# A fourth weight-staging buffer in the mixer, fed through the spare-part list, with the gate row and update scratch moved into the spent gate tile

A Trainium2 kernel in Tile, reviewed for correctness before it was run.

## The reference

~~~python
import jax, jax.numpy as jnp
from jax import lax
import numpy as np
D_MODEL = 1024
BATCH = 1
SEQ = 256
DEPTH = 2
N_ATTN_HEADS = 8
ATTN_HEAD_DIM = 64
ATTN_WIDTH = N_ATTN_HEADS * ATTN_HEAD_DIM
MOBA_BLOCK = 256
MOBA_TOPK = 3
Q_CHUNK = 16
CONV_WIDTH = 512
CONV_K = 3
N_BRANCH = 2
SPLIT_SIZES = (ATTN_WIDTH, ATTN_WIDTH, ATTN_WIDTH, CONV_WIDTH, CONV_WIDTH, CONV_WIDTH, D_MODEL, D_MODEL)
IN_COLS = sum(SPLIT_SIZES)
SPLIT_POINTS = tuple(int(s) for s in np.cumsum(SPLIT_SIZES)[:-1])
PEER_HEADS = 8
PEER_NKEYS = 128
PEER_EXPERTS = PEER_NKEYS * PEER_NKEYS
PEER_DKEY = 256
PEER_HALF = PEER_DKEY // 2
PEER_TOPK = 16
PEER_TOK_CHUNK = 128
NORM_EPS = 1e-6
MASK_VALUE = -1e30
kernel_name = "hybrid_moba_shortconv_peer_adaln"
def rmsnorm(x, g):
    xf = x.astype(jnp.float32)
    y = xf * lax.rsqrt(jnp.mean(xf * xf, axis=-1, keepdims=True) + NORM_EPS)
    return (y * g.astype(jnp.float32)).astype(x.dtype)
def alibi_slopes(n):
    return jnp.asarray(np.array([2.0 ** (-8.0 * (h + 1) / n) for h in range(n)], dtype=np.float32))
def moba_attention(q, k, v, slopes):
    B, S, H, hd = q.shape
    nb = -(-S // MOBA_BLOCK)
    pad = nb * MOBA_BLOCK - S
    ksel = min(MOBA_TOPK, nb - 1)
    scale = hd ** -0.5
    q = q.transpose(0, 2, 1, 3)
    k = jnp.pad(k.transpose(0, 2, 1, 3), ((0, 0), (0, 0), (0, pad), (0, 0)))
    v = jnp.pad(v.transpose(0, 2, 1, 3), ((0, 0), (0, 0), (0, pad), (0, 0)))
    kb = k.reshape(B, H, nb, MOBA_BLOCK, hd)
    vb = v.reshape(B, H, nb, MOBA_BLOCK, hd)
    qblk = jnp.arange(S, dtype=jnp.int32) // MOBA_BLOCK
    nc = S // Q_CHUNK
    def chunks(a):
        return jnp.moveaxis(a.reshape(B, H, nc, Q_CHUNK, *a.shape[3:]), 2, 0)
    xs = {"q": chunks(q), "start": jnp.arange(nc, dtype=jnp.int32) * Q_CHUNK}
    if ksel > 0:
        kmean = jnp.mean(kb.astype(jnp.float32), axis=3)
        gate = jnp.einsum("bhtd,bhnd->bhtn", q.astype(jnp.float32), kmean)
        past = jnp.arange(nb, dtype=jnp.int32)[None, :] < qblk[:, None]
        gate = jnp.where(past, gate, MASK_VALUE)
        _, idx = lax.top_k(gate, ksel)
        valid = idx < qblk[:, None]
        xs["idx"] = chunks(idx)
        xs["valid"] = chunks(valid)
    bi = jnp.arange(B)[:, None, None, None]
    hi = jnp.arange(H)[None, :, None, None]
    offs = jnp.arange(MOBA_BLOCK, dtype=jnp.int32)
    def body(xc):
        qc = xc["q"]
        start = xc["start"]
        pos_q = start + jnp.arange(Q_CHUNK, dtype=jnp.int32)
        own = start // MOBA_BLOCK
        k_own = lax.dynamic_index_in_dim(kb, own, axis=2, keepdims=False)
        v_own = lax.dynamic_index_in_dim(vb, own, axis=2, keepdims=False)
        d_own = pos_q[:, None] - (own * MOBA_BLOCK + offs)[None, :]
        s_own = (jnp.einsum("bhtd,bhsd->bhts", qc, k_own).astype(jnp.float32) * scale
                 - slopes[:, None, None] * d_own.astype(jnp.float32))
        s_own = jnp.where(d_own >= 0, s_own, MASK_VALUE)
        if ksel == 0:
            p = jax.nn.softmax(s_own, axis=-1).astype(v.dtype)
            return jnp.einsum("bhts,bhsd->bhtd", p, v_own)
        idxc = xc["idx"]
        validc = xc["valid"]
        k_g = kb[bi, hi, idxc]
        v_g = vb[bi, hi, idxc]
        pos_sel = idxc[..., None] * MOBA_BLOCK + offs
        d_sel = pos_q[None, None, :, None, None] - pos_sel
        s_sel = (jnp.einsum("bhtd,bhtjsd->bhtjs", qc, k_g).astype(jnp.float32) * scale
                 - slopes[None, :, None, None, None] * d_sel.astype(jnp.float32))
        s_sel = jnp.where(validc[..., None], s_sel, MASK_VALUE)
        s_all = jnp.concatenate([s_sel.reshape(B, H, Q_CHUNK, ksel * MOBA_BLOCK), s_own], axis=-1)
        p = jax.nn.softmax(s_all, axis=-1).astype(v.dtype)
        p_sel = p[..., : ksel * MOBA_BLOCK].reshape(B, H, Q_CHUNK, ksel, MOBA_BLOCK)
        p_own = p[..., ksel * MOBA_BLOCK:]
        return (jnp.einsum("bhts,bhsd->bhtd", p_own, v_own)
                + jnp.einsum("bhtjs,bhtjsd->bhtd", p_sel, v_g))
    out = lax.map(body, xs)
    return out.transpose(1, 0, 3, 2, 4).reshape(B, S, H * hd)
def gated_short_conv(b_gate, c_gate, h, w_conv):
    z = c_gate * h
    y = lax.conv_general_dilated(z, w_conv[:, None, :], window_strides=(1,),
                                 padding=[(CONV_K - 1, 0)],
                                 dimension_numbers=("NWC", "WIO", "NWC"),
                                 feature_group_count=CONV_WIDTH)
    return b_gate * y
def peer(h, w_query, sub_keys, expert_u, expert_v):
    B, S, D = h.shape
    T = B * S
    hf = h.reshape(T, D)
    q = (hf @ w_query).reshape(T, PEER_HEADS, 2, PEER_HALF)
    scores = jnp.einsum("thpd,hpnd->thpn", q, sub_keys).astype(jnp.float32)
    top_v, top_i = lax.top_k(scores, PEER_TOPK)
    cand_v = top_v[:, :, 0, :, None] + top_v[:, :, 1, None, :]
    cand_i = top_i[:, :, 0, :, None] * PEER_NKEYS + top_i[:, :, 1, None, :]
    cand_v = cand_v.reshape(T, PEER_HEADS, PEER_TOPK * PEER_TOPK)
    cand_i = cand_i.reshape(T, PEER_HEADS, PEER_TOPK * PEER_TOPK)
    best_v, best_pos = lax.top_k(cand_v, PEER_TOPK)
    expert_idx = jnp.take_along_axis(cand_i, best_pos, axis=-1)
    gates = jax.nn.softmax(best_v, axis=-1).astype(h.dtype)
    nc = T // PEER_TOK_CHUNK
    xs = {"h": hf.reshape(nc, PEER_TOK_CHUNK, D),
          "idx": expert_idx.reshape(nc, PEER_TOK_CHUNK, PEER_HEADS, PEER_TOPK),
          "g": gates.reshape(nc, PEER_TOK_CHUNK, PEER_HEADS, PEER_TOPK)}
    def body(xc):
        u = jnp.take(expert_u, xc["idx"], axis=0)
        vv = jnp.take(expert_v, xc["idx"], axis=0)
        a = jax.nn.gelu(jnp.einsum("td,thkd->thk", xc["h"], u))
        return jnp.einsum("thk,thkd->td", xc["g"] * a, vv)
    return lax.map(body, xs).reshape(B, S, D)
def setup_inputs(seed: int = 0) -> dict:
    key = jax.random.key(seed)
    ks = jax.random.split(key, 16)
    L, D = DEPTH, D_MODEL
    def nrm(k, shape, s):
        return jax.random.normal(k, shape, jnp.float32) * s
    return {
        "x": nrm(ks[0], (BATCH, SEQ, D), 1.0),
        "c": nrm(ks[1], (BATCH, D), 1.0),
        "norm1_g": 1.0 + nrm(ks[2], (L, D), 0.02),
        "norm2_g": 1.0 + nrm(ks[3], (L, D), 0.02),
        "w_ada": nrm(ks[4], (L, D, 6 * D), 0.5 * D ** -0.5),
        "b_ada": nrm(ks[5], (L, 6 * D), 0.02),
        "w_in": nrm(ks[6], (L, D, IN_COLS), D ** -0.5),
        "conv_w": nrm(ks[7], (L, CONV_K, CONV_WIDTH), CONV_K ** -0.5),
        "w_attn_proj": nrm(ks[8], (L, ATTN_WIDTH, D), ATTN_WIDTH ** -0.5),
        "w_conv_proj": nrm(ks[9], (L, CONV_WIDTH, D), CONV_WIDTH ** -0.5),
        "w_out": nrm(ks[10], (L, D, D), D ** -0.5),
        "w_query": nrm(ks[11], (L, D, PEER_HEADS * PEER_DKEY), D ** -0.5),
        "sub_keys": nrm(ks[12], (L, PEER_HEADS, 2, PEER_NKEYS, PEER_HALF), PEER_HALF ** -0.5),
        "expert_u": nrm(ks[13], (L, PEER_EXPERTS, D), D ** -0.5),
        "expert_v": nrm(ks[14], (L, PEER_EXPERTS, D), PEER_HEADS ** -0.5),
        "final_g": 1.0 + nrm(ks[15], (D,), 0.02),
    }
def reference(x, c, norm1_g, norm2_g, w_ada, b_ada, w_in, conv_w, w_attn_proj, w_conv_proj,
              w_out, w_query, sub_keys, expert_u, expert_v, final_g):
    B, S, D = x.shape
    slopes = alibi_slopes(N_ATTN_HEADS)
    for l in range(DEPTH):
        ada = (c @ w_ada[l] + b_ada[l])[:, None, :]
        sh1, sc1, g1, sh2, sc2, g2 = jnp.split(ada, 6, axis=-1)
        h = rmsnorm(x, norm1_g[l]) * (1.0 + sc1) + sh1
        proj = h @ w_in[l]
        q, k, v, b_gate, c_gate, hc, gate_a, gate_c = jnp.split(proj, SPLIT_POINTS, axis=-1)
        ya = moba_attention(q.reshape(B, S, N_ATTN_HEADS, ATTN_HEAD_DIM),
                            k.reshape(B, S, N_ATTN_HEADS, ATTN_HEAD_DIM),
                            v.reshape(B, S, N_ATTN_HEADS, ATTN_HEAD_DIM), slopes)
        yc = gated_short_conv(b_gate, c_gate, hc, conv_w[l])
        merged = (jax.nn.sigmoid(gate_a) * (ya @ w_attn_proj[l])
                  + jax.nn.sigmoid(gate_c) * (yc @ w_conv_proj[l]))
        x = x + g1 * (merged @ w_out[l])
        h = rmsnorm(x, norm2_g[l]) * (1.0 + sc2) + sh2
        x = x + g2 * peer(h, w_query[l], sub_keys[l], expert_u[l], expert_v[l])
    return rmsnorm(x, final_g)
_drawn_inputs = setup_inputs
def setup_inputs(seed=0):
    import zlib
    import numpy as np
    out = dict(_drawn_inputs(seed))
    spreads = {}
    factors = {}
    for name, (base, spread) in spreads.items():
        noise = np.random.default_rng([zlib.crc32(name.encode()), seed]).standard_normal(out[name].shape)
        drawn = base * np.exp(spread * noise) if base else spread * noise
        out[name] = __import__('jax').numpy.asarray(drawn.astype(out[name].dtype))
    for name, factor in factors.items():
        out[name] = (out[name] * factor).astype(out[name].dtype)
    return out
~~~

## The kernel before

This version passed the check below.

Parts that the change does not touch are left out, as marked.

~~~python
from collections import deque
from contextlib import ExitStack
import concourse.bass as bass
import concourse.tile as tile
from concourse import mybir
from concourse._compat import with_exitstack
F32 = mybir.dt.float32
F32R = mybir.dt.float32r
BF = mybir.dt.bfloat16
F16 = mybir.dt.float16
U32 = mybir.dt.uint32
AF = mybir.ActivationFunctionType
OP = mybir.AluOpType
AX = mybir.AxisListType
DEPTH, S, D = 2, 256, 1024
NT = S // 128
KD = D // 128
NH, HD = 8, 64
EPS = 1e-6
BIG = 3.0e32
LOW = -3.0e38
TB = 4
NE = 128
LAST = 122
NROWS, MORE = 8, (1, 3)
GROUPS = ("U0", "U1", "V0", "U2", "V1", "U3", "V2", "V3")
AHEAD = 2
NRAW, NRAW0 = 3, 5
NFIRST = (6, 2)
START = "cuuccvcuccvcc"
LAGS = (4, 3, 2, 1, 0)
WAIT = (4, 0)
WARM = (3, 6, 6)
LEAD = 4
POOL_START, POOL_MIX, POOL_PROJ = 0.5, (0.6, 0.4), 0.34
# ... lines 36 to 38 left out
def body(ctx: ExitStack, tc: tile.TileContext, d: dict, out: bass.AP):
    nc = tc.nc
    V, A, G, T = nc.vector, nc.scalar, nc.gpsimd, nc.tensor
    cst = ctx.enter_context(tc.tile_pool(name="cst", bufs=1))
    strm = ctx.enter_context(tc.tile_pool(name="strm", bufs=3))
    work = ctx.enter_context(tc.tile_pool(name="work", bufs=1))
    split = {}
    def open_split():
        split["stack"] = ExitStack()
        split["w"] = split["stack"].enter_context(tc.tile_pool(name="split", bufs=1))
    def open_h():
        split["h"] = split["stack"].enter_context(tc.tile_pool(name="hid", bufs=1))
    open_split()
    open_h()
    psum = ctx.enter_context(tc.tile_pool(name="psum", bufs=1, space=bass.MemoryType.PSUM))
    ctx.enter_context(tc.manual_schedule())
    def mm_ps(shape):
        return psum.tile(shape, F32, name="mm", bufs=2)
    def w_ps(shape):
        return psum.tile(shape, F32, name="wp", bufs=2)
    def y_ps(shape):
        return psum.tile(shape, F32, name="yp", bufs=4)
# ... lines 61 to 67 left out
    def ada_rows(l, r, k):
        a = d["w_adag"][l, r].rearrange("(k p) c -> k p c", p=128)
        return (("row", l, r, k), [(slice(0, 2), a[k:k + 2].rearrange("u p c -> p u c"))])
    def weave(main, extra, first=0):
        extra = deque(extra)
        res, n, m = [], len(extra), len(main) - first
        for i, g in enumerate(main):
            res.append(g)
            while extra and (n - len(extra)) * m < (i + 1 - first) * n:
                res.append(extra.popleft())
        assert not extra
        return res
    def take_groups():
        g = list(groups)
        groups.clear()
        return g
    stream = []
    for l in range(DEPTH):
# ... lines 86 to 96 left out
        if l == 0:
            cols = [ada_pair(0, 0, m) for m in range(KD)]
            parts = {"c": cols, "u": a[:n // 2], "v": a[n // 2:n // 2 + 2]}
            a = a[n // 2 + 2:]
            start = [parts[ch].pop(0) for ch in START]
            assert not any(parts.values())
            ex = [ada_pair(0, 2, m) for m in range(KD)] + ex
        else:
            ex = [ada_pair(l, 2, m) for m in range(KD)] + ex
        pairs("out", d["w_out"][l].rearrange("(k p) c -> k p c", p=128), 8)
# ... lines 107 to 109 left out
        if l == 0:
            a = start + weave(a, ex)
        else:
            a = weave(a, ex, 4)
        stream += a
        pairs("query", d["w_query"][l], 16)
        stream += take_groups()
        u_ap = d["expert_u"][l]
        v_ap = d["expert_v"][l].rearrange("(i j) c -> j i c", j=128)
        for kind, src in (("U", u_ap), ("V", v_ap)):
            for u in range(0, NE, 2):
                groups.append((kind, [(slice(0, 2), src[u:u + 2].rearrange("u p c -> p u c"))]))
        stream += take_groups()
    state = {"dma": 0, "unit": 0, "out": 0, "out0": 0, "v": 0}
    raws = {}
    place = {}
    for i, g in enumerate(stream):
        if g[0] in ("query", "U"):
            place[i] = place.get(i - 1, -9) + 1
    spare = []
    spare_of = {}
    def spare_part(i):
        if i in place:
            for j, (last, _) in enumerate(spare):
                if place[i] <= last:
                    spare_of[i] = spare.pop(j)
                    return spare_of[i][1]
        return None
    def give_back(part):
        spare.append(part)
        spare.sort(key=lambda p: p[0])
    in_step = {"on": False, "n": 0, "marks": cst.tile([1, DEPTH * NE // 2], F32, name="marks")}
    early = ExitStack()
    first = early.enter_context(tc.tile_pool(name="first", bufs=1))
    def load_ahead():
        while state["dma"] < len(stream):
            kind, parts = stream[state["dma"]]
            if state["dma"] < len(START):
                if state["out0"] == NRAW0:
                    return
                t = first.tile([128, 2, D], F32, name="raw0", bufs=NRAW0)
                state["out0"] += 1
            elif (t := spare_part(state["dma"])) is not None:
                pass
            elif state["out"] < NRAW:
                t = strm.tile([128, 2, D], F32, name="raw", bufs=NRAW)
                state["out"] += 1
            else:
                return
            if kind == "V" and in_step["on"]:
                mark = in_step["marks"][0:1, in_step["n"]:in_step["n"] + 1]
                in_step["n"] += 1
                V.memset(mark, 0.0)
                nc.sync.dma_start(mark, d["c"][:, 0:1])
            for s, ap in parts:
                nc.sync.dma_start(t[:, s], ap)
            raws[state["dma"]] = t
            state["dma"] += 1
    xt = cst.tile([128, NT, D], F32, name="xt")
    cbc = cst.tile([128, D], F32, name="cbc")
    xh = first.tile([128, KD, S], F32, name="xh")
    crow = xh[:, 0:4].rearrange("p k s -> p (k s)")
    V.memset(crow, 0.0)
    nc.sync.dma_start(crow[0:1], d["c"])
    for t in range(NT):
        nc.sync.dma_start(xt[:, t], d["x"][t * 128:(t + 1) * 128])
    ss = cst.tile([128, 16], F32, name="ss")
    eps = cst.tile([128, 1], F32, name="eps")
    V.memset(eps, EPS)
    A.activation(ss[:, 15:16], eps, AF.Sqrt)
    bcol = cst.tile([128, DEPTH, 4, KD], F32, name="bcol")
    nc.scalar.dma_start(bcol, d["b_ada"])
    ngc = cst.tile([128, DEPTH, 2, KD], F32, name="ngc")
    nc.scalar.dma_start(ngc, d["norm_g"])
    ccol = cst.tile([128, KD], F32, name="ccol")
    nc.scalar.dma_start(ccol, d["c_col"])
    cw = cst.tile([128, DEPTH, 4, 3], F32, name="cw")
    nc.scalar.dma_start(cw, d["conv_w"])
    load_ahead()
    ones = cst.tile([128, 128], F32, name="ones")
    V.memset(ones, 1.0)
# ... lines 191 to 193 left out
    dist = first.tile([128, 384], F32, name="dist")
    distances(dist)
    ident = cst.tile([128, 128], F32, name="ident")
    V.tensor_scalar(ident, dist[:, :128], 0.0, None, op0=OP.is_equal)
    iot = cst.tile([128, 512], BF, name="iot")
    G.iota(iot, pattern=[[1, 512]], base=0, channel_multiplier=0, allow_small_or_imprecise_dtypes=True)
    iotf = cst.tile([128, 128], F32, name="iotf")
    G.iota(iotf, pattern=[[1, 128]], base=0, channel_multiplier=0, allow_small_or_imprecise_dtypes=True)
    io16 = cst.tile([128, 16], BF, name="io16")
# ... lines 203 to 207 left out
    adac = cst.tile([128, DEPTH, 4, KD], F32, name="adac")
    acol = cst.tile([128, DEPTH, 2, KD], F32, name="acol")
    later = []
    def after(n, fn):
        later.append([n, fn])
    def tick():
        due = [x for x in later if x[0] <= 0]
        for x in due:
            later.remove(x)
            x[1]()
        for x in later:
            x[0] -= 1
    acc_of = {}
    def gate_begin(l, r):
        acc = work.tile([128, D], F32, name=f"acc{r}")
        G.memset(acc, 0.0)
        nc.gpsimd.dma_start(acc[0:1], d["b_gate"][l, r:r + 1])
        acc_of[l, r] = acc
    def gate_row(pool, l, r):
        acc = acc_of.pop((l, r))
        g = pool.tile([128, D], F32, name="row")
        for q in range(2):
            ps = w_ps([128, 512])
            T.matmul(ps, ones, acc[:, q * 512:(q + 1) * 512], start=True, stop=True)
            A.activation(g[:, q * 512:(q + 1) * 512], ps, AF.Copy)
        return g
    def ada_unit(kind, o, raw):
        what, l, r, k = kind
        if what == "row":
            acc = acc_of[l, r]
            V.scalar_tensor_tensor(acc, raw, ccol[:, k + o:k + o + 1], acc, op0=OP.mult, op1=OP.add)
            return
        col = adac[:, l, r + o, k:k + 1]
        V.scalar_tensor_tensor(raw, raw, 1.0, cbc, op0=OP.mult, op1=OP.mult, accum_out=col)
        if o == 1:
            V.tensor_tensor(adac[:, l, r:r + 2, k], adac[:, l, r:r + 2, k], bcol[:, l, r:r + 2, k], op=OP.add)
# ... lines 244 to 253 left out
            pol["acc"] -= 1.0
            return G
        return V
    def next_unit():
        i = state["unit"]
        if i >= 2 * len(stream):
            return False
        g, o = divmod(i, 2)
        kind = stream[g][0]
        if kind in ("query", "U", "V"):
            return False
        raw = raws[g][:, o]
        state["unit"] += 1
        if o == 1:
            raws.pop(g)
            state["out0" if g < len(START) else "out"] -= 1
        if isinstance(kind, tuple):
            ada_unit(kind, o, raw)
            load_ahead()
            return True
        state["v"] += kind == "v"
        if g < len(START) and (kind == "qk" or state["v"] == 3):
            h = first.tile([128, D], F32R, name="wh0", bufs=NFIRST[0] + 1)
            lo = first.tile([128, D], F32R, name="wl0", bufs=NFIRST[0] + 1)
        else:
            src = split["w"]
            if more["pool"] is not None:
                src = (split["w"],) * 3 + (more["pool"],) * 2
                src = src[more["n"] % 5]
                more["n"] += 1
            h = src.tile([128, D], F32R, name="wh", bufs=3 if src is split["w"] else 2)
            lo = src.tile([128, D], F32R, name="wl", bufs=3 if src is split["w"] else 2)
        A.activation(h, raw, AF.Copy)
        ready.append((kind, h, lo))
        if o == 1:
            load_ahead()
        l_engine().tensor_tensor(lo, raw, f(h), op=OP.subtract)
        return True
    def dense(kind):
        while isinstance(stream[state["unit"] // 2][0], tuple):
            next_unit()
        g = state["unit"] // 2
        assert stream[g][0] == kind and state["unit"] % 2 == 0
        return raws[g]
    def dense_done():
        g = state["unit"] // 2
        raws.pop(g)
        state["unit"] += 2
        if g in spare_of:
            give_back(spare_of.pop(g))
        else:
            state["out"] -= 1
        load_ahead()
    bg = deque()
    credit = [0.0]
    def fill(budget):
        credit[0] = min(credit[0] + budget, 4000.0)
        while bg and credit[0] > 0:
            cost = next(bg[0], -1)
            if cost is None:
                return
            if cost < 0:
                bg.popleft()
            else:
                credit[0] -= cost
    def unit(kind):
        n = AHEAD + (2 if more["pool"] is not None and kind != "out" else 0)
        while len(ready) < n + 1 and next_unit():
            pass
        return take(kind)
    def take(kind):
        k, h, lo = ready.popleft()
        assert k == kind, (k, kind)
        return h, lo
    def step(ps, h, lo, mh, ml, k, first, last):
        c = slice(k * 128, (k + 1) * 128)
        T.matmul(ps, h[:, c], mh[:, k], start=first, stop=False)
        T.matmul(ps, h[:, c], ml[:, k], start=False, stop=False)
        T.matmul(ps, lo[:, c], mh[:, k], start=False, stop=last)
    def still(ps, h, lo, mh, ml, nk):
        for k in range(nk):
            step(ps, h, lo, mh, ml, k, k == 0, k == nk - 1)
    def warm_sqrt():
        A.activation(ss[:, 15:16], eps, AF.Sqrt)
    def square(pool, t, q, e=None):
        s = pool.tile([128, 512], BF, name="sq", bufs=2)
        x, a = xt[:, t, q * 512:(q + 1) * 512], ss[:, 2 * t + q:2 * t + q + 1]
        if e is None:
            A.activation(s, x, AF.Square, scale=D ** -0.5, accum_out=a)
        else:
            e.scalar_tensor_tensor(s, x, 1.0 / D, x, op0=OP.mult, op1=OP.mult, accum_out=a)
    def turned(xps, t, q):
        for k in range(4 * q, 4 * q + 4):
            T.transpose(xps[k // 2][:, k % 2, t * 128:(t + 1) * 128], xt[:, t, k * 128:(k + 1) * 128], ident)
    def keep_warm(n):
        if n:
            ps = y_ps([128, 512])
            for _ in range(n):
                T.matmul(ps, iot[:, :128], iot, start=True, stop=True)
    def turned_ps():
        return [mm_ps([128, 2, S]) for _ in range(2)] + [w_ps([128, 2, S]) for _ in range(2)]
    def finish(pool, ys, row, kind, last):
        ws = [unit(kind), take(kind)]
        for t in range(NT):
            for i, (sh, sl) in enumerate(last):
                across(ys, sh, sl, *ws[i], False, i == 1, [t])
            if t:
                while len(ready) < 2 and next_unit():
                    pass
            update(pool, ys, row, t, None, range(NT)[-1])
        return turn_x()
    def update(pool, ys, row, t, xg_fg, last_t, ops=()):
        for q in range(2):
            tmp = pool.tile([128, 512], F32, name="tmp", bufs=2)
            c = slice(q * 512, (q + 1) * 512)
            V.tensor_tensor(tmp, ys[2 * t + q], row[:, c], op=OP.mult)
            for _ in range(2):
                if ops:
                    ops.popleft()()
            V.tensor_tensor(xt[:, t, c], xt[:, t, c], tmp, op=OP.add)
            if ops:
                ops.popleft()()
            square(pool, t, q)
            if xg_fg is not None:
                xg, fg = xg_fg
                e = V if t == last_t and q else G
                e.tensor_tensor(xg[:, t, c], xt[:, t, c], fg[:, c], op=OP.mult)
    def turn_x(order=(0, 1)):
        xps = turned_ps()
        for t in order:
            for q in range(2):
                if t == order[1] and q:
                    keep_warm(WARM[0])
                turned(xps, t, q)
        keep_warm(WARM[1])
        return xps
    def scale(xg, t, y, *engines):
        for q, e in enumerate(engines):
            c = slice(q * 512, (q + 1) * 512)
            if e is A:
                A.activation(xg[:, t, c], xg[:, t, c], AF.Copy, scale=y)
            else:
                e.tensor_scalar(xg[:, t, c], xg[:, t, c], y, None, op0=OP.mult)
        nc.sync.dma_start(out[t * 128:(t + 1) * 128], xg[:, t])
# ... lines 398 to 406 left out
    def rstd():
        y, ops = rstd_ops(0, NT)
        for i, op in enumerate(ops):
            op()
            if i == 1:
                while 1 < len(ready) < 3 and next_unit():
                    pass
        return y
    def rms_row(between=lambda: None):
        dg = work.tile([128, NT, 128], F32, name="dg")
        y = rstd()
        for t in range(NT):
            if t:
                A.activation(dg[:, t], ident, AF.Copy, scale=y[:, t:t + 1])
            else:
                V.tensor_scalar(dg[:, t], ident, y[:, t:t + 1], None, op0=OP.mult)
        ps = y_ps([128, S])
        for t in range(NT):
            T.matmul(ps[:, t * 128:(t + 1) * 128], ones, dg[:, t], start=True, stop=True)
        between()
# ... lines 427 to 429 left out
    def first_norm(xps):
# ... lines 431 to 433 left out
        hh = split["h"].tile([128, KD, S], F32R, name="hh")
        hl = split["h"].tile([128, KD, S], F32R, name="hl")
        n = NFIRST[0]
        ws, reach, nv = [], [], 0
        pss = [(y_ps if i < 4 else mm_ps)([128, S]) for i in range(n)]
        vp = [w_ps([128, 512]) for _ in range(NT)]
        k = 0
        def shift(k):
            a, b = acol[:, 0, 0, k:k + 1], adac[:, 0, 0, k:k + 1]
            z = work.tile([128, S], F32, name="hf", bufs=4)
            A.activation(hh[:, k], xh[:, k], AF.Identity, bias=b, scale=a)
            A.activation(z, xh[:, k], AF.Identity, bias=b, scale=a)
            (V if k == KD - 1 else G).tensor_tensor(hl[:, k], z, f(hh[:, k]), op=OP.subtract)
        def products(nu, nk):
            new = [(i, x) for i in range(nu) for x in range(reach[i], nk)]
# ... lines 449 to 456 left out
        todo = []
        while k < KD or len(ws) < n:
            for fn in todo:
                fn()
            todo = []
            next_unit()
            if ready and ready[0][0] == "qk":
                ws.append(take("qk"))
                reach.append(0)
            while k < KD and (0, 0, k) in done:
                shift(k)
                k += 1
            todo.append(lambda a=len(ws), b=k: products(a, b))
            while ready and ready[0][0] == "v" and k >= 2 * nv + 2:
                todo.append(lambda w=take("v"), u=nv: v_unit(vp, hh, hl, *w, u))
                nv += 1
# ... lines 473 to 480 left out
    def v_unit(vp, hh, hl, h, lo, u):
        for kk in range(2):
            k = 2 * u + kk
            for t in range(NT):
                ts = slice(t * 128, (t + 1) * 128)
                c = slice(kk * 512, (kk + 1) * 512)
# ... lines 487 to 489 left out
    def norm(l, w, kind, xps):
        rr = rms_row()
        keep_warm(WARM[2])
        hh = split["h"].tile([128, KD, S], F32R, name="hh")
        hl = split["h"].tile([128, KD, S], F32R, name="hl")
        ws, pss = [], []
        def products(k, low):
            if not ws:
                while len(ready) < 2:
                    next_unit()
                ws.extend(take(kind) for _ in range(2))
                pss.extend(y_ps([128, S]) for _ in range(2))
            c = slice(k * 128, (k + 1) * 128)
            for (h, lo), ps in zip(ws, pss):
                if low:
                    T.matmul(ps, h[:, c], hl[:, k], start=False, stop=(k == KD - 1))
                else:
                    T.matmul(ps, h[:, c], hh[:, k], start=(k == 0), stop=False)
                    T.matmul(ps, lo[:, c], hh[:, k], start=False, stop=False)
        def shift(k):
            z = work.tile([128, S], F32, name="hf", bufs=4)
            V.scalar_tensor_tensor(z, xps[k // 2][:, k % 2], acol[:, l, w, k:k + 1], rr, op0=OP.mult, op1=OP.mult)
            b = adac[:, l, 2 * w, k:k + 1]
            if k == 0:
                V.tensor_scalar(hh[:, k], z, b, None, op0=OP.add)
            else:
                A.activation(hh[:, k], z, AF.Identity, bias=b)
                if k % 2:
# ... lines 518 to 520 left out
        for k in range(KD):
            while len(zs) < LEAD and k + len(zs) < KD:
                zs.append(shift(k + len(zs)))
            z, b = zs.popleft()
            if k % 2:
                G.tensor_tensor(hl[:, k], z, f(hh[:, k]), op=OP.subtract)
            else:
                V.scalar_tensor_tensor(hl[:, k], z, b, f(hh[:, k]), op0=OP.add, op1=OP.subtract)
            products(k, False)
# ... lines 530 to 533 left out
    def norm_full(l, xps, hf):
        rr = rms_row()
        keep_warm(WARM[2])
        raw = dense("query")
        pss = [y_ps([128, S]) for _ in range(2)]
        for k in range(KD):
            z = work.tile([128, S], F32, name="hf", bufs=4)
            V.scalar_tensor_tensor(z, xps[k // 2][:, k % 2], acol[:, l, 1, k:k + 1], rr, op0=OP.mult, op1=OP.mult)
            A.activation(hf[:, k], z, AF.Identity, bias=adac[:, l, 2, k:k + 1])
            for x in range(2):
                T.matmul(pss[x], raw[:, x, k * 128:(k + 1) * 128], hf[:, k], start=(k == 0), stop=(k == KD - 1))
        dense_done()
        return pss
    def mixer(pool, l, hh, hl, pss, vp=None):
        more["pool"], more["n"] = pool, 0
        qT = pool.tile([128, 4, S], F32, name="qT")
        kT = pool.tile([128, 4, S], F32, name="kT")
        def qk_done(b, ps):
            if b % 2:
                A.activation(kT[:, b // 2], ps, AF.Copy)
            else:
                A.activation(qT[:, b // 2], ps, AF.Copy, scale=HD ** -0.5)
        n = len(pss)
        for b in range(n):
            qk_done(b, pss[b])
        dist = pool.tile([128, 384], F32, name="dist")
        distances(dist)
        for t in range(NT):
            c = dist[:, t * 128:128 + t * 256]
            G.affine_select(c, c, pattern=[[-1, 128 * (t + 1)]], compare_op=OP.is_ge, fill=BIG,
                            base=128 * t, channel_multiplier=1)
        yah = pool.tile([128, 4, S], F32R, name="yah")
        yal = pool.tile([128, 4, S], F32R, name="yal")
        P, PT, PV = {}, {}, {}
        both = ((0, slice(0, 128)), (1, slice(128, 384)))
        def scores(n):
# ... lines 570 to 574 left out
            p = pool.tile([128, 384], F32, name="p", bufs=5)
            st = pool.tile([128, 6], F32, name="st", bufs=5)
            P[n] = (p, st)
            V.scalar_tensor_tensor(p, dist, -2.0 ** -(n + 1), ps, op0=OP.mult, op1=OP.add)
            for t, c in both:
                V.tensor_reduce(st[:, t:t + 1], p[:, c], axis=AX.X, op=OP.max, negate=True)
        def exps(n):
            p, st = P[n]
# ... lines 583 to 589 left out
        def turn(n):
# ... lines 591 to 593 left out
            PT[n] = pool.tile([128, 384], F32, name="pt", bufs=2)
            A.activation(PT[n], ps, AF.Copy)
            P.pop(n)
        def values(n):
            b, o = divmod(n, 2)
# ... lines 599 to 603 left out
            T.matmul(ps[:, 128:], vt[:, 1, c], PT[n][:, 256:], start=False, stop=True)
            PT.pop(n)
            if o == 1:
                A.activation(yah[:, b], PV[b], AF.Copy)
# ... lines 608 to 614 left out
        vt = pool.tile([128, NT, 512], F32, name="vt")
        if vp is None:
            vp = [w_ps([128, 512]) for _ in range(NT)]
            for u in range(4):
                v_unit(vp, hh, hl, *unit("v"), u)
                tick()
        for t in range(NT):
            A.activation(vt[:, t], vp[t], AF.Copy)
        for b in range(n, 8):
# ... lines 624 to 629 left out
        ych = pool.tile([128, 4, S], F32R, name="ych")
        ycl = pool.tile([128, 4, S], F32R, name="ycl")
        zt = pool.tile([128, 4, S + 2], F32, name="zt")
        V.memset(zt[:, :, 0:2], 0.0)
        bt, ct = None, None
        for i in range(12):
# ... lines 636 to 640 left out
            if kind == 0:
                bt = pool.tile([128, S], F32, name="bt", bufs=2)
                A.activation(bt, ps, AF.Copy)
            elif kind == 1:
                ct = pool.tile([128, S], F32, name="ct", bufs=1)
                A.activation(ct, ps, AF.Copy)
            else:
                V.tensor_tensor(zt[:, b, 2:], ps, ct, op=OP.mult)
                yc = pool.tile([128, S], F32, name="yc", bufs=2)
# ... lines 650 to 658 left out
        gt = pool.tile([128, 16, S], F32, name="gt")
        for i in range(16):
# ... lines 661 to 663 left out
            still(ps, h, lo, hh, hl, KD)
            A.activation(gt[:, i], ps, AF.Sigmoid)
            tick()
        pol["pool"] = POOL_PROJ
        mh = pool.tile([128, KD, S], F32R, name="mh")
        ml = pool.tile([128, KD, S], F32R, name="ml")
        for u in range(4):
            pr = []
            for yh, yl in ((yah, yal), (ych, ycl)):
                h, lo = unit("proj")
                ps = mm_ps([128, 2, S]) if yh is yah else w_ps([128, 2, S])
                for m in range(2):
                    still(ps[:, m], h[:, m * 512:(m + 1) * 512], lo[:, m * 512:(m + 1) * 512], yh, yl, 4)
                pr.append(ps)
                tick()
            s = slice(2 * u, 2 * u + 2)
            t1, t2 = gt[:, s], gt[:, 8 + 2 * u:10 + 2 * u]
            V.tensor_tensor(t1, pr[0], t1, op=OP.mult)
            V.tensor_tensor(t2, pr[1], t2, op=OP.mult)
            V.tensor_tensor(t1, t1, t2, op=OP.add)
            A.activation(mh[:, s], t1, AF.Copy)
            V.tensor_tensor(ml[:, s], t1, f(mh[:, s]), op=OP.subtract)
        load_keys(l, 0)
        load_keys(l, 4)
        row = None
        ys = [y_ps([128, 512]) for _ in range(4)]
        for k in range(KD - 2):
            h, lo = unit("out")
            if k == 4:
                row = gate_row(pool, l, 0)
                warm_sqrt()
            across(ys, mh[:, k], ml[:, k], h, lo, k == 0, False)
            tick()
        pol["pool"] = 1.0
        more["pool"] = None
        return finish(pool, ys, row, "out", [(mh[:, k], ml[:, k]) for k in (KD - 2, KD - 1)])
    def across(ys, sh, sl, h, lo, first, last, ts=range(NT)):
        for t in ts:
            ts = slice(t * 128, (t + 1) * 128)
            for q in range(2):
                c = slice(q * 512, (q + 1) * 512)
                T.matmul(ys[2 * t + q], sh[:, ts], h[:, c], start=first, stop=False)
                T.matmul(ys[2 * t + q], sh[:, ts], lo[:, c], start=False, stop=False)
                T.matmul(ys[2 * t + q], sl[:, ts], h[:, c], start=False, stop=last)
    def route(pool, t, q, s4, sel, l, idx, whole):
        tv = pool.tile([128, 4, 16], F32, name="tv", bufs=2)
        ti = pool.tile([128, 4, 16], U32, name="ti", bufs=2)
        for i in range(4):
            while i == 2 and not whole():
                yield None
            s = s4[:, i]
            V.max(tv[:, i, 0:8], s)
            V.max_index(ti[:, i, 0:8], tv[:, i, 0:8], s)
            V.match_replace(s, tv[:, i, 0:8], s, LOW)
            V.max(tv[:, i, 8:16], s)
            V.max_index(ti[:, i, 8:16], tv[:, i, 8:16], s)
            yield 1700
        tf = pool.tile([128, 4, 16], BF, name="tf", bufs=2)
# ... lines 722 to 727 left out
        bv = pool.tile([128, 2, 16], F32, name="bv", bufs=2)
        bp = pool.tile([128, 2, 16], U32, name="bp", bufs=2)
        for n in range(2):
            s = cand[:, n].rearrange("p a b -> p (a b)")
            V.max(bv[:, n, 0:8], s)
            V.max_index(bp[:, n, 0:8], bv[:, n, 0:8], s)
            V.match_replace(s, bv[:, n, 0:8], s, LOW)
            V.max(bv[:, n, 8:16], s)
            V.max_index(bp[:, n, 8:16], bv[:, n, 8:16], s)
            yield 2300
# ... lines 738 to 741 left out
        pos = pool.tile([128, 2, 32], U32, name="pos", bufs=2)
# ... lines 743 to 745 left out
        posf = pool.tile([128, 2, 32], BF, name="posf", bufs=2)
# ... lines 747 to 749 left out
        for x in range(2):
            oh = pool.tile([128, 2, 16, 16], BF, name="oh")
# ... lines 752 to 757 left out
        if idx is not None:
            e = pool.tile([128, 32], F32, name="ei", bufs=2)
# ... lines 760 to 763 left out
    def shares(pool, sel, heads):
        n = heads.stop - heads.start
        g = sel[:, 2, 16 * heads.start:16 * heads.stop].rearrange("p (n k) -> p n k", n=n)
        sm = pool.tile([128, 8], F32, name="sm", bufs=2)
# ... lines 768 to 770 left out
    def factors(sel, iT, jT, gT):
        for i, o in enumerate((iT, jT, gT)):
            ps = w_ps([128, 128])
            T.transpose(ps, sel[:, i], ident)
            if i:
                V.tensor_copy(o, ps)
            else:
                V.tensor_scalar(o, ps, -1.0, None, op0=OP.mult)
    keys = deque()
    def load_keys(l, n):
        keys.append(work.tile([128, 4, 128], F32, name="sk", bufs=2))
        nc.scalar.dma_start(keys[-1], d["sub_keys"][l][:, n:n + 4])
    def query(l, hf, pss, pool, got, step):
        pend = None
        banks, s4s = {}, {}
        def score(n, qs):
            if n % 2 == 0:
                for t in range(NT):
                    banks[t] = w_ps([128, 2, 128])
            if n % 4 == 0:
                banks["k"] = keys.popleft()
            for t in range(NT):
                T.matmul(banks[t][:, n % 2], qs[:, t * 128:(t + 1) * 128], banks["k"][:, n % 4],
                         start=True, stop=True)
            if n % 2:
                for t in (1, 0):
                    if n % 4 == 1:
                        s4s[t] = pool.tile([128, 4, 128], F32, name=f"sc{t}", bufs=4 - 2 * t)
                    A.activation(s4s[t][:, n % 4 - 1:n % 4 + 1], banks[t], AF.Copy)
                    got(t, n // 4, s4s[t], n % 4 == 3)
        for n in range(16):
# ... lines 802 to 810 left out
            qs = pool.tile([128, S], F32, name="qs", bufs=2)
# ... lines 812 to 820 left out
    def experts(es, xp, rp, low, halves, pairs, hot, l, hf, pss):
        sel = [xp.tile([128, 3, 128], F32, name=f"sel{t}") for t in range(NT)]
        idx = xp.tile([128, 128], U32, name="idx")
        av = xp.tile([128, 128], F32, name="av")
        cv = xp.tile([128, 128], F32, name="cv")
        y1 = xp.tile([128, D], F32, name="y1")
        h1 = xp.tile([128, D], F32, name="h1")
        iT = xp.tile([128, 128], F32, name="iT")
        jT = xp.tile([128, 128], F32, name="jT")
        gT = xp.tile([128, 128], F32, name="gT")
# ... lines 831 to 879 left out
        def route_all():
# ... lines 881 to 895 left out
            yield 1500
        def got(t, q, s4, last):
            scores[t, q] = s4
            if last:
                whole.add((t, q))
        def step(n):
            fill(3600 if n < 9 else 2400)
            issue()
            if n >= 9:
# ... lines 905 to 936 left out
        for e in range(0, NE, 4):
            ps = mm_ps([128, 4, 128])
            for u in range(0, 4, 2):
                raw = dense("U")
                for x in range(2):
# ... lines 942 to 944 left out
                    if bg:
                        fill(1350)
                    elif e >= 64:
                        i = e + u + x
                        while done[0] < 34 and done[0] * (NE - begun[0]) < 35 * (i + 1 - begun[0]):
                            next(weighing, None)
                            done[0] += 1
# ... lines 952 to 956 left out
            A.activation(halves[e // 64][:, e % 64:e % 64 + 4], ps, AF.Gelu_apprx_tanh)
        spare.clear()
        for _ in weighing:
            pass
        weighing = weigh(1)
        ys.extend(y_ps([128, 512]) for _ in range(2))
        ys.extend(y1[:, q * 512:(q + 1) * 512] for q in range(2))
        row = fg = None
        left = len(tasks) + len(flying)
        in_step["on"] = True
        xg = None
        def finish_block(t, last_t):
            update(tail, ys, row, t, xg, last_t)
            if xg:
                y, ops = rstd_ops(t, t + 1)
                for op in ops:
                    op()
                scale(xg[0], t, y, V, A)
        for e in range(0, NE, 2):
            if e == 64:
                for _ in weighing:
                    pass
                low.close()
                if l + 1 < DEPTH:
                    open_split()
                tail = es.enter_context(tc.tile_pool(name="tail", bufs=1))
                free.extend(tail.tile([128, D], F32, name=f"rows{i}") for i in range(MORE[l]))
                if l + 1 == DEPTH:
                    fg = tail.tile([128, D], F32, name="fg")
                    nc.scalar.dma_start(fg, bass.AP(tensor=d["final_g"].tensor, offset=d["final_g"].offset,
                                                    ap=[[0, 128], [1, D]]))
            if e == 112:
                row = gate_row(tail, l, 1)
                if fg is not None:
                    xg = tail.tile([128, NT, D], F32, name="xg"), fg
            if e == 120:
                warm_sqrt()
            raw = dense("V")
            for x in range(2):
                i = e + x
                for q in range(2):
                    T.matmul(ys[q], halves[i // 64][:, i % 64], raw[:, x, q * 512:(q + 1) * 512],
                             start=(i == 0), stop=(i == NE - 1))
                if x:
                    next(weighing, None)
                while len(tasks) + len(flying) > left * (1 - (i + 1) / LAST):
                    if not flying:
                        break
                    use()
# ... lines 1006 to 1008 left out
            if e == LAST:
                assert not flying
                finish_block(1, 0)
        pol["pool"] = 1.0
        finish_block(0, 0)
        if not xg:
            while len(ready) < 2 and next_unit():
                pass
        xps = None if xg else turn_x((1, 0))
        es.close()
        return xps
    for t in range(NT):
        for q in range(2):
            square(first, t, q)
    xps = turned_ps()
    for t in range(NT):
        for q in range(2):
            turned(xps, t, q)
    pol["pool"] = POOL_START
    for l in range(DEPTH):
        if l:
            open_h()
        h = norm(l, 0, "qk", xps) if l else first_norm(xps)
        gate_begin(l, 0)
        gate_begin(l, 1)
        early.close()
        pol["pool"] = POOL_MIX[l]
        with ExitStack() as es:
            xps = mixer(es.enter_context(tc.tile_pool(name="mix", bufs=1)), l, *h)
        es = ExitStack()
        xp = es.enter_context(tc.tile_pool(name="exp", bufs=1, side="right"))
        hf = xp.tile([128, KD, S], F32, name="hfull")
        split["stack"].close()
        rp = es.enter_context(tc.tile_pool(name="route", bufs=1, side="right"))
        low = ExitStack()
        halves = [stack.enter_context(tc.tile_pool(name=f"act{n}", bufs=1, side="right", reuse_waits="tile"))
                  .tile([128, 64, 128], F32, name=f"a{n}") for n, stack in (("h", es), ("l", low))][::-1]
        for b in range(8):
            part = halves[b // 4][:, b % 4 * 16:b % 4 * 16 + 16].rearrange("p j t -> p (j t)")
            give_back((8 * b + 1, part.rearrange("p (u c) -> p u c", u=2)))
        pairs = [xp.tile([128, 2, D], F32, name=f"rows{i}") for i in range(NROWS // 2)]
        for t in pairs:
            give_back((-5, t))
        hot = xp.tile([128, 9, 256], F32, name="hot")
        give_back((29, hot[:, :8].rearrange("p a b -> p (a b)").rearrange("p (u c) -> p u c", u=2)))
        load_ahead()
        pss = norm_full(l, xps, hf)
        xps = experts(es, xp, rp, low, halves, pairs, hot, l, hf, pss)
def lay_out(i):
# ... lines 1058 to 1060 left out
    L = DEPTH
# ... lines 1062 to 1094 left out
def build(arrays):
# ... lines 1096 to 1098 left out
    for k, a in arrays.items():
        d[k] = nc.dram_tensor(f"in_{k}_dram", a.shape, mybir.dt.from_np(a.dtype), kind="ExternalInput").ap()
    o = nc.dram_tensor("out_0_dram", (S, D), F32, kind="ExternalOutput").ap()
# ... lines 1102 to 1111 left out
~~~

## The change

The mixer streams its weights through three 8 KiB staging tiles. This version gives it a fourth, `raw4`, so that the sync queue can run one group further ahead. The existing spare-part list hands the tile out under rank -100, so only mixer groups take it and expert groups do not. The space comes from `gt`, whose contents are spent once the projections have merged: it now holds the gate row and the two update scratch tiles, so the mix pool does not grow.

~~~diff
--- before.py
+++ after.py
@@ -124,9 +124,11 @@
     raws = {}
     place = {}
     for i, g in enumerate(stream):
         if g[0] in ("query", "U"):
-            place[i] = place.get(i - 1, -9) + 1
+            place[i] = max(place.get(i - 1, -9), -9) + 1
+        elif g[0] != "V" and i >= len(START):
+            place[i] = -100
     spare = []
     spare_of = {}
     def spare_part(i):
         if i in place:
@@ -222,11 +224,10 @@
         acc = work.tile([128, D], F32, name=f"acc{r}")
         G.memset(acc, 0.0)
         nc.gpsimd.dma_start(acc[0:1], d["b_gate"][l, r:r + 1])
         acc_of[l, r] = acc
-    def gate_row(pool, l, r):
+    def gate_row(g, l, r):
         acc = acc_of.pop((l, r))
-        g = pool.tile([128, D], F32, name="row")
         for q in range(2):
             ps = w_ps([128, 512])
             T.matmul(ps, ones, acc[:, q * 512:(q + 1) * 512], start=True, stop=True)
             A.activation(g[:, q * 512:(q + 1) * 512], ps, AF.Copy)
@@ -265,9 +266,12 @@
         raw = raws[g][:, o]
         state["unit"] += 1
         if o == 1:
             raws.pop(g)
-            state["out0" if g < len(START) else "out"] -= 1
+            if g in spare_of:
+                give_back(spare_of.pop(g))
+            else:
+                state["out0" if g < len(START) else "out"] -= 1
         if isinstance(kind, tuple):
             ada_unit(kind, o, raw)
             load_ahead()
             return True
@@ -351,21 +355,21 @@
             for _ in range(n):
                 T.matmul(ps, iot[:, :128], iot, start=True, stop=True)
     def turned_ps():
         return [mm_ps([128, 2, S]) for _ in range(2)] + [w_ps([128, 2, S]) for _ in range(2)]
-    def finish(pool, ys, row, kind, last):
+    def finish(pool, ys, row, kind, last, tmps):
         ws = [unit(kind), take(kind)]
         for t in range(NT):
             for i, (sh, sl) in enumerate(last):
                 across(ys, sh, sl, *ws[i], False, i == 1, [t])
             if t:
                 while len(ready) < 2 and next_unit():
                     pass
-            update(pool, ys, row, t, None, range(NT)[-1])
+            update(pool, ys, row, t, None, range(NT)[-1], (), tmps)
         return turn_x()
-    def update(pool, ys, row, t, xg_fg, last_t, ops=()):
+    def update(pool, ys, row, t, xg_fg, last_t, ops=(), tmps=None):
         for q in range(2):
-            tmp = pool.tile([128, 512], F32, name="tmp", bufs=2)
+            tmp = tmps[q] if tmps else pool.tile([128, 512], F32, name="tmp", bufs=2)
             c = slice(q * 512, (q + 1) * 512)
             V.tensor_tensor(tmp, ys[2 * t + q], row[:, c], op=OP.mult)
             for _ in range(2):
                 if ops:
@@ -545,8 +549,10 @@
         dense_done()
         return pss
     def mixer(pool, l, hh, hl, pss, vp=None):
         more["pool"], more["n"] = pool, 0
+        give_back((-100, pool.tile([128, 2, D], F32, name="raw4")))
+        load_ahead()
         qT = pool.tile([128, 4, S], F32, name="qT")
         kT = pool.tile([128, 4, S], F32, name="kT")
         def qk_done(b, ps):
             if b % 2:
@@ -689,15 +695,18 @@
         ys = [y_ps([128, 512]) for _ in range(4)]
         for k in range(KD - 2):
             h, lo = unit("out")
             if k == 4:
-                row = gate_row(pool, l, 0)
+                row = gate_row(gt[:, 0:4].rearrange("p a s -> p (a s)"), l, 0)
                 warm_sqrt()
             across(ys, mh[:, k], ml[:, k], h, lo, k == 0, False)
             tick()
         pol["pool"] = 1.0
         more["pool"] = None
-        return finish(pool, ys, row, "out", [(mh[:, k], ml[:, k]) for k in (KD - 2, KD - 1)])
+        assert not spare_of
+        spare.clear()
+        return finish(pool, ys, row, "out", [(mh[:, k], ml[:, k]) for k in (KD - 2, KD - 1)],
+                      [gt[:, 4 + 2 * q:6 + 2 * q].rearrange("p a s -> p (a s)") for q in range(2)])
     def across(ys, sh, sl, h, lo, first, last, ts=range(NT)):
         for t in ts:
             ts = slice(t * 128, (t + 1) * 128)
             for q in range(2):
@@ -985,9 +994,9 @@
                     fg = tail.tile([128, D], F32, name="fg")
                     nc.scalar.dma_start(fg, bass.AP(tensor=d["final_g"].tensor, offset=d["final_g"].offset,
                                                     ap=[[0, 128], [1, D]]))
             if e == 112:
-                row = gate_row(tail, l, 1)
+                row = gate_row(tail.tile([128, D], F32, name="row"), l, 1)
                 if fg is not None:
                     xg = tail.tile([128, NT, D], F32, name="xg"), fg
             if e == 120:
                 warm_sqrt()
~~~

## The check

The check is the build for the chip, then a run in the instruction-level simulator with its race detector on. The run must end, and the outputs must be finite and agree with the reference within bounds. The ways it can end:

A. it passes
B. a data race: two accesses to the same memory (SBUF, PSUM or DRAM) that nothing orders, a PSUM bank conflict among them
C. a semaphore race: a wait that different increments can meet, or an increment or clear that is not ordered with a wait and can change what the wait sees
D. deadlock or hang: instructions wait on each other for ever, whether the build finds the cycle, the simulator stops, or the run times out
E. NaN or inf turns up in an output or on the way
F. wrong values: finite, but they differ from the reference by more than the check allows
G. a read of memory that was never written or still holds another tile's data, or an access out of bounds
H. the build refuses the kernel: no space, an operand or instruction that the hardware rules do not allow, or a check of the builder such as low-precision accumulation
I. the chip stops the program with an error

## The review, before the run

**Space.** `raw4` is [128, 2, 1024] fp32, 8 KiB per partition. The mix pool loses `row` (4 KiB) and `tmp` (2 × 2 KiB), so the balance is zero.

**Reuse of `gt`.** The last readers of `gt[:, 0:8]` are the `mh` and `ml` operations of the projection loop. `gate_row` writes `gt[:, 0:4]` at `k == 4`, and the scratch pair takes `gt[:, 4:6]` and `gt[:, 6:8]`. The shapes are 1024 and 512 columns, with no overlap. Tile orders these as accesses to one tile. Safe.

**Ranks.** The first query group still gets `max(-100, -9) + 1 = -8`, so query and U ranks do not move. Neither can take a spare of rank -100. Mixer groups of layer 1 could take any spare, but their loads start only in the V phase, after `spare.clear()`. Safe.

**`assert not spare_of`.** `unit("out")` at k = 5 fills `ready` to three, so all eight out units are split by then. Only an ada group behind the last out group could still hold the spare.
- Layer 1: with 16 extras woven from the fifth of 28 main groups, no extra trails.
- Layer 0: 23 main groups and probably 24 extras (some lines are hidden) put one extra last, at index 59.
- If groups 13 to 15 sit in `strm` when the mixer starts, the spare serves 16, 20, …, 56. It is then back in the list in time. A different phase could trip the assert.

**Order of release and last read in `next_unit`.** This place deserves the least trust. For the second half of a group (`o == 1`) the trace is:
1. `give_back(spare_of.pop(g))`
2. `A.activation(h, raw, AF.Copy)`
3. `load_ahead()`
4. `l_engine().tensor_tensor(lo, raw, f(h), op=OP.subtract)`

With the `strm` tiles this order was harmless. `load_ahead` called `strm.tile(...)`, which made a new tile. Its first DMA waits until the old tile is released, and the release depends on every accessor, including the subtraction traced afterwards.

`raw4` is never allocated again: `spare_part` returns the same AP. The spare has just gone back and the spare list is tried before `strm`, so this very `load_ahead` takes it for the next mixer group. It traces `nc.sync.dma_start(t[:, s], ap)` into both halves.

In trace order the DMA writes `raw4[:, 1]` first and the subtraction reads it second. Tile makes the DMA wait for the `h` copy, then makes the subtraction wait for the DMA. The result is `lo = raw_next - h_old`, cleanly synchronised and wrong.

`step` adds `h·mh + h·ml + lo·mh`, about `raw_next·mh`. The second unit of such a group is effectively multiplied by another group's weights. That is an error of the size of the result, not a rounding residue.

**How often.** The four buffers rotate, so the spare serves about every fourth group. Ada groups escape, because `ada_unit` is traced before its `load_ahead`. The first half of a group escapes too, because its subtraction was traced in an earlier call.
- Layer 0 nearly alternates weight and ada groups, so the starting phase decides. Starting at 16 hits weight groups every time.
- Layer 1 repeats M E M E M. A stride of 4 over a period of 5 must land on weight groups.

At least one layer is therefore corrupted. The existing spare users, query and U, were safe because `dense_done` runs after their readers.

**Deadlock.** The DMA waits on the earlier `h` copy and the subtraction waits on the DMA. Earlier `strm` DMAs wait on subtractions that stand earlier in the V or G queue. There is no cycle. The first load of `raw4` waits on tiles of pools closed before it (in layer 0 the `first` tiles), whose accessors are all already traced.

**Race, NaN, stale reads.** All accesses go through tracked tiles. The wrong weights are finite and of ordinary size. `raw4` is written by DMA before any read. The PSUM banks, matmul start/stop flags and expert path are unchanged.

Chances: A 4%, B 1%, C 1%, D 2%, E 1%, F 85%, G 2%, H 4%, I 0%.

Forecast: F

## The result

The version gave wrong values.

~~~text
output 0 (1, 256, 1024): relative error 3.900e-01 (under 2e-2 is asked for); farthest at (0, 82, 595): -0.4025864601135254 for 3.7961061000823975
~~~

## Why

**The fault.** In `next_unit`, the refill of a staging buffer is traced before the last read of what it holds. For the second half of a weight group (`o == 1`) the order is:

1. `give_back(spare_of.pop(g))`
2. `A.activation(h, raw, AF.Copy)`
3. `load_ahead()`
4. `l_engine().tensor_tensor(lo, raw, f(h), op=OP.subtract)`

Steps 2 to 4 are the old order. It was harmless with `t = strm.tile([128, 2, D], F32, name="raw", bufs=NRAW)`. Each call there makes a new tile, and its first write needs a slot that the old tile gives up only after all its accessors, the later subtraction included. The trace order of refill and subtraction did not matter.

The change lets the same path use `raw4`, which is allocated once per mixer and then passed round as one access pattern. No new tile separates one group from the next, so only trace order says which contents a read means.

**How the wrong values arise.** After step 1 the part is back in `spare` with rank -100. `load_ahead` tries `spare_part` before `strm`. If the next group in the stream is a mixer group, its rank is also -100, so `place[i] <= last` holds and it gets `raw4` at once. `nc.sync.dma_start(t[:, s], ap)` then writes both halves.

In trace order that DMA follows the `h` copy and precedes the subtraction. Tile makes the DMA wait for the copy, and makes the subtraction wait for the DMA. The subtraction yields `raw_next - h_old` where `raw_old - h_old` was meant.

`step` and `across` form `h·mh + h·ml + lo·mh`. With the bad `lo` the sum is about `raw_next·mh`: the weights of a later group in place of the unit's own. That is an error of the size of the product, not of a rounding residue. It fits a relative error of 3.900e-01 and a worst element of -0.40 for 3.80. Both accesses are ordered and the numbers are finite, so no race, stale read or NaN is reported.

First halves are safe, because their subtraction was traced in the call before. Ada groups are safe, because `ada_unit` is traced before its `load_ahead`. The query and U users of spare parts release through `dense_done`, which `norm_full` calls after its matmuls.

**Smallest repair (not run).** In `next_unit`, move

`if o == 1:`
`    load_ahead()`

below the line `l_engine().tensor_tensor(lo, raw, f(h), op=OP.subtract)`. The `give_back` may stay where it is, since it only edits a Python list and nothing shown between it and the moved call takes from that list.

The subtraction is then traced first and reads its own group, and the refill DMA waits for it as a write after a read. By reading, this cures the fault. For `strm` tiles it adds no wait that the slot release did not already impose. The DMA can no longer start after the `h` copy alone, but that start was the error.

**Not part of the fault, by reading.** The moved gate row and the two scratch views taken from `gt`, passed to `update` as `tmps`, reuse a tile whose last readers are traced earlier. The rank change keeps query and U groups at their old ranks and away from `raw4`.

**What is not settled.** The result gives one final error, with no intermediate tensor and no repaired run. Which groups and how many units were damaged, and in which layer, depends partly on stream-building lines left out above. No run excludes a second, smaller fault.

## On a chip

The fault would do the same harm on a chip: the subtraction waits for the refill's completion, at which point the new bytes have landed, so it reads the next group's weights and gives finite wrong results with no error. This rests on the trace order in the code and on the Trainium skill's DMA page, "DMA: Bandwidth & Descriptors", which says that the full semaphore increment means all data has landed.

## The review in hindsight

The review named the fault and the right letter. The deciding step was to ask what had made the old order safe: "With the `strm` tiles this order was harmless", set against "`raw4` is never allocated again: `spare_part` returns the same AP". From there the trace order of `load_ahead()` and the subtraction settled both the cause and the class: the accesses are synchronised, so it is wrong values and not a race.

Putting the bad `lo` into the three-term product was also useful. It showed that the error of a damaged unit is as large as that unit's product, and not a rounding residue that a bound of 2e-2 would absorb.

One part is stated more firmly than the printed code allows. The strides over layer 0 and layer 1 ("a stride of 4 over a period of 5 must land on weight groups") rest on counts of main and extra groups built partly in lines left out. The review marks this only for layer 0's extras. The result does not say which layer was damaged, so those counts remain unconfirmed, but the forecast did not need them exactly.

## What to carry to other kernels

When a buffer changes from one allocated per use to one long-lived tile handed round by a Python free list, check that every reader of the old contents is traced before the call that can refill it. A fresh tile waits for all accessors of its predecessor, later-traced ones included; a reused access pattern gets only trace order. A refill traced too early is synchronised into wrong values, so a clean race detector does not show that each read gets the contents that were meant.
